# A change to a kernel

A Trainium2 kernel in Tile. Each change is traced through the code before it is run; then its result is given, and at the end why.

## The inputs

From the reference program:

~~~python
D_MODEL = 1024
BATCH = 1
SEQ = 512
DEPTH = 2
ROPE_THETA = 500000.0
EPS = 1e-6
NEG = -1e30
Q_BLOCK = 128
GROUP_WIDTH = D_MODEL // 4
D_MIX = 4 * GROUP_WIDTH
MLA_HEADS = 4
MLA_NOPE = 64
MLA_ROPE = 32
MLA_QK = MLA_NOPE + MLA_ROPE
MLA_V = GROUP_WIDTH // MLA_HEADS
MLA_Q_RANK = 256
MLA_KV_RANK = 128
CONV_WIDTH = 3
SG_CHUNK = 128
SG_GROUPS = 4
SG_GDIM = GROUP_WIDTH // SG_GROUPS
MOBA_HEADS = 4
MOBA_HD = GROUP_WIDTH // MOBA_HEADS
MOBA_ROT = MOBA_HD // 4
MOBA_BLOCK = 256
MOBA_TOPK = 3
SPLIT_SIZES = (
    MLA_Q_RANK, MLA_KV_RANK, MLA_ROPE, GROUP_WIDTH,
    GROUP_WIDTH, GROUP_WIDTH, GROUP_WIDTH, GROUP_WIDTH,
    GROUP_WIDTH, GROUP_WIDTH, GROUP_WIDTH,
    GROUP_WIDTH, GROUP_WIDTH, GROUP_WIDTH, GROUP_WIDTH,
)
D_IN = 3488
kernel_name = "hybrid_parallel_mla_conv_sgmlp_moba"
_drawn_inputs = setup_inputs
def setup_inputs(seed: int = 0) -> dict:
    key = jax.random.key(seed)
    ks = jax.random.split(key, 24)
    L, D, GW = DEPTH, D_MODEL, GROUP_WIDTH
    f32 = jnp.float32
    def nrm(k, shape, scale):
        return jax.random.normal(k, shape, f32) * scale
    def gain(k, shape):
        return 1.0 + 0.05 * jax.random.normal(k, shape, f32)
    x = jax.random.normal(ks[0], (BATCH, SEQ, D), f32)
    offset = jax.random.randint(ks[1], (BATCH, 1), 0, 4096, dtype=jnp.int32)
    positions = (offset + jnp.arange(SEQ, dtype=jnp.int32)[None, :]).astype(jnp.int32)
    return {
        "x": x,
        "positions": positions,
        "norm_g": gain(ks[2], (L, D)),
        "w_in": nrm(ks[3], (L, D, D_IN), D ** -0.5),
        "mla_q_norm_g": gain(ks[4], (L, MLA_Q_RANK)),
        "mla_w_uq": nrm(ks[5], (L, MLA_Q_RANK, MLA_HEADS * MLA_QK), MLA_Q_RANK ** -0.5),
        "mla_kv_norm_g": gain(ks[6], (L, MLA_KV_RANK)),
        "mla_w_ukv": nrm(ks[7], (L, MLA_KV_RANK, MLA_HEADS * (MLA_NOPE + MLA_V)), MLA_KV_RANK ** -0.5),
        "mla_q_g": gain(ks[8], (L, MLA_QK)),
        "mla_k_nope_g": gain(ks[9], (L, MLA_NOPE)),
        "mla_k_rope_g": gain(ks[10], (L, MLA_ROPE)),
        "conv_w": nrm(ks[11], (L, CONV_WIDTH, GW), CONV_WIDTH ** -0.5),
        "sg_ln_g": gain(ks[12], (L, GW)),
        "sg_ln_b": nrm(ks[13], (L, GW), 0.02),
        "sg_w": nrm(ks[14], (L, SG_GROUPS, SG_CHUNK, SG_CHUNK), SG_CHUNK ** -0.5),
        "sg_b": 1.0 + nrm(ks[15], (L, SG_GROUPS, SG_CHUNK), 0.1),
        "moba_q_g": gain(ks[16], (L, MOBA_HD)),
        "moba_k_g": gain(ks[17], (L, MOBA_HD)),
        "w_out": nrm(ks[18], (L, D_MIX, D), D_MIX ** -0.5),
    }
def setup_inputs(seed=0):
    import zlib
    import numpy as np
    out = dict(_drawn_inputs(seed))
    spreads = {}
    factors = {'mla_q_norm_g': 8.0,
     'mla_kv_norm_g': 8.0,
     'mla_q_g': 8.0,
     'mla_k_nope_g': 8.0,
     'mla_k_rope_g': 8.0,
     'sg_ln_g': 4.139,
     'sg_ln_b': 8.0,
     'moba_q_g': 8.0,
     'moba_k_g': 8.0}
    for name, (base, spread) in spreads.items():
        noise = np.random.default_rng([zlib.crc32(name.encode()), seed]).standard_normal(out[name].shape)
        drawn = base * np.exp(spread * noise) if base else spread * noise
        out[name] = __import__('jax').numpy.asarray(drawn.astype(out[name].dtype))
    for name, factor in factors.items():
        out[name] = (out[name] * factor).astype(out[name].dtype)
    return out
~~~

## The kernel

This version passes the check below. Parts that the changes do not touch are left out, as marked.

~~~python
from contextlib import ExitStack
import heapq
import math
import concourse.bass as bass
import concourse.tile as tile
from concourse import mybir
from concourse.masks import make_identity
from concourse._compat import with_exitstack
F32 = mybir.dt.float32
F32R = mybir.dt.float32r
I32 = mybir.dt.int32
AF = mybir.ActivationFunctionType
ALU = mybir.AluOpType
AX = mybir.AxisListType
P = 128
S = 512
NT = S // P
D = 1024
KT = D // P
DEPTH = 2
D_IN = 3488
GW = 256
EPS = 1e-6
# ... lines 24 to 32 stand in the diff
PAIRS = {}
LOPRIO = -5
ROPEB, ROPES = 400.0, 1500.0
EARLY = ('sq0', 'sq1', 'sq2')
YORDER, YCUT = (2, 3, 0, 1, 4, 6, 5, 7), 6
WORDER = (1, 0, 2, 3)
SEVEN = (0, 1)
STOK = (1,)
SPROD = ("p11", "p21", "p3", "p4", "p2", "p1", "p22")
SSUMS = {"p3": 0, "p2": 1, "p1": 2, "p22": 0}
SEQ1 = ['p11', 'ga0', 'p21', 'p3', 'ga1', 'p4', 'p2', 'ch0', 'p1', 'p22', 'cc0', 'gd0', 'gd1', 'su0', 'gc0', 'cb0', 'gb0', 'ch1', 'cc1', 'cb1', 'gb1', 'su1', 'gc1']
K0, K1, KK = (2, 3, 0, 1), (4, 5, 6, 7), (0, 2, 3, 1)
ZPROD = ("b11", "t3", "b21", "t4", "t2", "t1", "b22")
TS0 = 62000.0
TAIL = ((0, 256), (256, 512))
C_CQ, C_KV, C_GA, C_CH, C_CB, C_CC, C_GB = 0, 256, 416, 672, 928, 1184, 1440
C_SU, C_SV, C_GC, C_MQ, C_MK, C_MV, C_GD = 1696, 1952, 2208, 2464, 2720, 2976, 3232
def dram(ap, offset, pattern):
    return bass.AP(tensor=ap.tensor, offset=ap.offset + offset, ap=pattern)
def split_const(v, bits):
    e = math.floor(math.log2(abs(v))) + 1
    q = 2.0 ** (e - bits)
    a = round(v / q) * q
    return a, v - a
class Event:
    def __init__(self):
        self.t, self.waiters = None, []
class Order:
    def __init__(self):
        self.now = 0.0
        self.clk = {"A": 0.0, "V": 0.0, "G": 0.0, "D": 0.0}
        self.heap, self.seq = [], 0
        self.pe_end, self.fill_until, self.fill = 0.0, 0.0, None
    def spawn(self, gen, due=None, prio=0):
        heapq.heappush(self.heap, (self.now if due is None else due, prio, self.seq, gen))
        self.seq += 1
    def set(self, ev, t):
        ev.t = t
        for prio, gen in ev.waiters:
            self.spawn(gen, self.now, prio)
        ev.waiters = []
    def resume(self, prio, gen):
        try:
            w = next(gen)
        except StopIteration:
            return
        if isinstance(w, Event):
            if w.t is None:
                w.waiters.append((prio, gen))
            else:
                self.spawn(gen, self.now, prio)
        else:
            self.spawn(gen, w, prio)
    def run(self):
        while self.heap:
# ... lines 88 to 95 left out
class Slots:
    def __init__(self, order, n, make):
        self.o, self.make, self.free = order, make, [0.0] * n
        self.ev = []
    def get(self, ch, *a):
        if self.free:
            self.free.sort()
            t = self.free.pop(0)
        else:
            e = Event()
            self.ev.append(e)
            yield e
            t = e.slot
        ch.t = max(ch.t, t)
        return self.make(*a)
    def put(self, ch):
        if self.ev:
            e = self.ev.pop(0)
            e.slot = ch.t
            self.o.set(e, self.o.now)
        else:
            self.free.append(ch.t)
# ... lines 118 to 128 left out
class Chain:
    def __init__(self, o, t=None):
        self.o = o
        self.t = o.now if t is None else t
        self.pe_t = None
        self.slack, self.lazy = SLACK, False
    def _emit(self, e, cost, f, a, k):
        while max(self.t, self.o.clk[e] if self.lazy else 0.0) > self.o.now + self.slack:
# ... lines 137 to 150 left out
        return self._emit("G", 290 + 2.0 * free_size(a[0]), f, a, k)
    def pow(self, f, *a, **k):
        return self._emit("G", 400 + 165 * free_size(a[0]), f, a, k)
    def pe(self, cost, f, *a, **k):
        if self.t != self.pe_t:
            while self.t + PEMARGIN > self.o.now:
                yield self.t + PEMARGIN
        if self.o.now < self.o.fill_until:
            for _ in range(int((self.o.now - self.o.pe_end) * FILL / (430.0 if self.o.now < 9000.0 else 220.0))):
                self.o.fill()
        self.o.now += cost
        self.o.pe_end = self.o.now
        self.t = self.pe_t = self.o.now + PELAT
        f(*a, **k)
    def wait(self, ev):
        while ev.t is None:
            yield ev
        self.t = max(self.t, ev.t)
def cost(n):
    return max(n / 2.4, 107.0) + 2.0
@with_exitstack
def hybrid_trunk(ctx: ExitStack, tc: tile.TileContext, x, positions, norm_g, w_c, w_f, w_t, w_o, mla_q_norm_g,
                 mla_w_uq, mla_kv_norm_g, mla_w_ukv, mla_q_g, mla_k_nope_g, mla_k_rope_g, conv_w,
                 sg_ln_g, sg_ln_b, sg_w, sg_b, moba_q_g, moba_k_g, out):
    nc = tc.nc
    V, A, G, PE = nc.vector, nc.scalar, nc.gpsimd, nc.tensor
    cst = ctx.enter_context(tc.tile_pool(name="cst", bufs=1))
    lay = ctx.enter_context(tc.tile_pool(name="lay", bufs=1))
    big = ctx.enter_context(tc.tile_pool(name="big", bufs=1))
    rawp = ctx.enter_context(tc.tile_pool(name="rawp", bufs=NRAW))
    wsp = ctx.enter_context(tc.tile_pool(name="wsp", bufs=NW))
    t2p = ctx.enter_context(tc.tile_pool(name="t2p", bufs=NT2))
    wk = ctx.enter_context(tc.tile_pool(name="wk", bufs=1))
    v4p = ctx.enter_context(tc.tile_pool(name="v4p", bufs=4))
    tkp = ctx.enter_context(tc.tile_pool(name="tkp", bufs=2))
    pp = ctx.enter_context(tc.tile_pool(name="pp", bufs=1))
    sm = ctx.enter_context(tc.tile_pool(name="sm", bufs=8))
    ps = ctx.enter_context(tc.tile_pool(name="ps", bufs=1, space=bass.MemoryType.PSUM))
    dr = ctx.enter_context(tc.tile_pool(name="dr", bufs=1, space=bass.MemoryType.DRAM))
    ctx.enter_context(tc.manual_schedule())
    o = Order()
    def psum_slots(tag, n):
        return Slots(o, n, lambda name: ps.tile([P, S], F32, tag=tag, bufs=n, name=name))
    accS, trS, sS = psum_slots("acc", 3), psum_slots("tr", 2), psum_slots("s", 3)
    t2S = Slots(o, NT2, lambda name, dt=F32: t2p.tile([P, S], dt, tag="t2", name=name))
    v4S = Slots(o, 4, lambda name, shape, dt: v4p.tile(shape, dt, tag="v4", name=name))
    ydS = Slots(o, 2, lambda name, shape, dt: big.tile(shape, dt, tag="yd", bufs=2, name=name))
    tkS = Slots(o, 2, lambda name, d: tkp.tile([P, NT, 4, d], F32, tag="tk", name=name))
    hS = Slots(o, 2, lambda name: wk.tile([P, D], F32, tag="h", bufs=2, name=name))
    yaS = Slots(o, 1, lambda name: wk.tile([P, S], F32, tag="ya", name=name))
    obS = Slots(o, 1, lambda name: wk.tile([P, S], F32, tag="ob", name=name))
    zzS = Slots(o, 1, lambda name, dt=F32: wk.tile([P, S + 2], dt, tag="zz", name=name))
    def p_slots(tag, n, dt):
        return Slots(o, 1, lambda name: pp.tile([P, n], dt, tag=tag, name=name))
    pS = [p_slots(f"p{i}", (i + 1) * P, F32) for i in range(NT)]
# ... lines 206 to 214 stand in the diff
    def split_scaled(ch, hi, lo, src, g):
        if o.clk["V"] + 600.0 < o.clk["A"]:
            yield from ch.dve(V.tensor_scalar, hi, src, g, None, op0=ALU.mult)
        else:
            yield from ch.act(A.activation, hi, src, AF.Copy, scale=g)
        yield from ch.dve(V.scalar_tensor_tensor, lo, in0=src, scalar=g, in1=hi.bitcast(F32),
                          op0=ALU.mult, op1=ALU.subtract)
    def mm3(ch, n, dst, sh, sl, mh, ml, first, last, go_on=False, low=None):
        c = cost(n)
        k = dict(skip_group_check=True) if go_on else {}
        yield from ch.pe(c, PE.matmul, dst, sh, mh, start=first, stop=False, **k)
        yield from ch.pe(c, PE.matmul, dst, sh, ml, start=False, stop=False, **k)
        if low is not None:
            yield from ch.wait(low)
        yield from ch.pe(c, PE.matmul, dst, sl, mh, start=False, stop=last, **k)
    def dma(ch, nbytes, dst, src):
        o.clk["D"] = max(o.clk["D"], ch.t) + nbytes / 360.0
        nc.sync.dma_start(dst, src)
        ch.t = o.clk["D"] + 2000.0
    x1d = dr.tile([S, D], F32, name="x1d")
# ... lines 235 to 241 stand in the diff
            n = self.a * self.b
            return (self.hi[:, :n].rearrange("p (a b) -> p a b", a=self.a),
                    self.lo[:, :n].rearrange("p (a b) -> p a b", a=self.a))
    units, order = {}, []
    early = []
    def early_make(name):
        i = early.pop(0)
        return tuple(y[:, 2 * i:2 * i + 2, :].rearrange("p k n -> p (k n)") for y in (yTh, yTl))
    eS = Slots(o, 0, early_make)
    def early_put(ch):
        early[:] = [0, 1, 2]
        for _ in range(3):
            eS.put(ch)
    def add_unit(*a):
        u = Unit(*a)
        units[u.name] = u
        u.idx = len(order)
        order.append(u)
    tsum = {(l, n): dr.tile([2, P, 1024], F32, name=f"{n}_{l}") for l in SEVEN for n in ("t1", "t2", "t3", "t4")}
    tsum_ev = {(l, n, j): Event() for l, n in tsum for j in range(2)}
    ysc = {l: dr.tile([KT, P, S], F32, name=f"ysc_{l}") for l in SEVEN}
    def quad(l, n, j):
        return w_o[l, int(n[2]) - 1, (K0 if n[1] == "1" else K1)[2 * j] // 2]
    def z_src(l, n, j):
        return tsum[l, n][j] if n in ("t1", "t2", "t3", "t4") else quad(l, n, j)
    psum_w = {(l, n): dr.tile([2, P, 1024], F32, name=f"{n}_{l}") for l in STOK for n in ("p1", "p2", "p3", "p4")}
    tsum_ev.update({(l, n, j): Event() for l, n in psum_w for j in range(2)})
    def p_src(l, n, j):
        return psum_w[l, n][j] if len(n) == 2 else w_t[l, int(n[2]) - 1, 2 * int(n[1]) - 2 + j]
    def t_sums(*streams):
        gap = 4000.0 if len(streams) == 1 else 3000.0
        for i in range(3):
            steps = []
            for l, src, t, b in streams:
                for n, x, y in (((f"{t}1", f"{b}11", f"{b}12"), (f"{t}3", f"{b}12", f"{b}22")),
                                ((f"{t}2", f"{t}1", f"{b}22"),), ((f"{t}4", f"{t}2", f"{b}21"),))[i]:
                    steps += [(l, src, n, x, y, j) for j in range(2)]
            for l, src, n, x, _, j in steps:
                o.clk["D"] = max(o.clk["D"], o.now) + 1500.0
                nc.sync.dma_start(src(l, n, j), src(l, x, j))
                yield o.now + gap
            yield o.now + gap
            for l, src, n, _, y, j in steps:
                o.clk["G"] = max(o.clk["G"], o.now) + 1000.0
                nc.gpsimd.dma_start(src(l, n, j), src(l, y, j), accum_op=ALU.add, max_dma_last_dim=1024)
                o.set(tsum_ev[l, n, j], o.now + 10000.0)
                yield o.now + gap
            yield o.now + (8000.0 if len(streams) == 1 else 0.0)
    FEATS = ["ga0", "ga1", "ch0", "ch1", "cb0", "cb1", "cc0", "cc1", "gb0", "gb1", "su0", "su1",
             "gc0", "gc1", "gd0", "gd1"]
    TOKS = {"sq": ("sv", "mq"), "kv": ("mk", "mv")}
    SEQ = ["sq", "ga0", "ga1", "kv", "su0", "gc0", "ch0", "cc0", "gd0", "gd1",
           "cb0", "gb0", "ch1", "cc1", "cb1", "gb1", "su1", "gc1"]
    for l in range(DEPTH):
        for kq in range(4):
            add_unit(w_c[l, kq], 2, 416, f"c{kq}_{l}")
        add_unit(mla_w_uq[l], 2, 384, f"uq_{l}")
        add_unit(mla_w_ukv[l], 1, 512, f"ukv_{l}")
        for n in SEQ1 if l in STOK else SEQ:
            if n in SPROD:
                for j in range(2):
                    add_unit(p_src(l, n, j), 2, 512, f"{n}{j}_{l}")
            elif n in TOKS:
                for kq in range(4):
                    add_unit(w_t[l, list(TOKS).index(n), kq], 2, 512, f"{n}{kq}_{l}")
            else:
                add_unit(w_f[l, FEATS.index(n)], 8, P, f"{n}_{l}")
        if l in SEVEN:
            for n in ZPROD:
                for j in range(2):
                    add_unit(z_src(l, n, j), 2, 512, f"{n}{j}_{l}")
            continue
        for half in range(2):
            for kq in WORDER:
                add_unit(w_o[l, half, kq], 2, 512, f"wo{half}{kq}_{l}")
# ... lines 317 to 334 stand in the diff
            n = u.a * u.b
            if u.name == "c0_0":
                for i in range(2):
                    sl = slice(i * n // 2, (i + 1) * n // 2)
                    ch = Chain(o)
                    dma(ch, P * n * 2, u.raw[:, sl], u.src[:, sl])
                    o.set(u.landed[i], ch.t)
                    if i == 0:
                        load_xk(1, 2)
            else:
                dma(ch, P * n * 4, u.raw[:, :n], u.src)
            o.set(u.loaded, ch.t)
            for e in LOAD_HOOKS.pop(u.name, ()):
                e()
            yield o.now
    def split_units(i0, i1):
        for u in order[i0:i1]:
# ... lines 352 to 372 stand in the diff
                    g = pcol[:, c:c + 1]
                if o.clk["V"] + 600.0 < o.clk["A"] and u.idx > 3 or u.idx == 0 and i == 0:
                    if g is None:
                        yield from c2.dve_fast(V.tensor_copy, hi, raw)
                    else:
# ... lines 378 to 406 stand in the diff
    def shared(slots, n):
        left = [n]
        def put(ch):
            left[0] -= 1
            if left[0] == 0:
                slots.put(ch)
        return put
    nhalf = cst.tile([P, 4], F32, name="nhalf")
    G.memset(nhalf, -0.5)
    ident = cst.tile([P, P], F32, name="ident")
    make_identity(nc, ident)
    maskb = cst.tile([P, S], F32, name="maskb")
    cosT = cst.tile([P, NT, 16], F32, name="cosT")
    sinT = cst.tile([P, NT, 16], F32, name="sinT")
    yTh = big.tile([P, KT - 2, S], F32R, name="yTh")
    yTl = big.tile([P, KT - 2, S], F32R, name="yTl")
    G.memset(maskb, 0.0)
    G.affine_select(out=maskb[:, 384:512], in_=maskb[:, 384:512], pattern=[[-1, P]], base=0,
                    channel_multiplier=1, compare_op=ALU.is_ge, fill=BIG)
    junk = cst.tile([P, GW], F32, name="junk")
    pg = cst.tile([P, NT + KT], F32, name="pg")
    posf, gcol = pg[:, 0:NT], pg[:, NT:]
    inv = cst.tile([P, 16], F32, name="inv")
    nc.scalar.dma_start(junk[0:NT, 0:P].bitcast(I32), dram(positions, 0, [[P, NT], [1, P]]))
    nc.scalar.dma_start(junk[NT:NT + KT, P:2 * P], dram(norm_g, 0, [[P, KT], [1, P]]))
    G.tensor_copy(junk[0:NT, P:2 * P], junk[0:NT, 0:P].bitcast(I32))
    for i in range(16):
        G.memset(inv[:, i:i + 1], THETA ** (-i * 2.0 / 32))
    one_box = run_now(zzS.get(Chain(o), "ones", F32R))
    coef = one_box[0][:, 256:272].bitcast(F32).rearrange("p (f i) -> p f i", f=2)
    zz_put = shared(zzS, 2)
    for i in range(8):
        G.memset(coef[:, 0, i:i + 1], (-1.0) ** (8 - i) / math.factorial(16 - 2 * i))
        if i < 7:
            G.memset(coef[:, 1, i:i + 1], (-1.0) ** (7 - i) / math.factorial(15 - 2 * i))
    rope_ev = Event()
    def rope_tables():
        ch = Chain(o)
        sc = yield from t2S.get(ch, "rope_scratch")
        def carve(i):
            return sc[:, i * 64:(i + 1) * 64].rearrange("p (t i) -> p t i", t=NT)
        ang, z, cp, sp = (carve(i) for i in range(4))
        kk = [carve(4 + i) for i in range(3)]
        tmp = carve(7)
        both = sc[:, 2 * 64:4 * 64].rearrange("p (f x) -> p f x", f=2)
        zz2 = sc[:, 64:2 * 64].unsqueeze(1).to_broadcast([P, 2, 64])
        ch.slack = ROPES
        def ready():
            while max(o.clk["G"], ch.t) > o.now + ROPES:
                yield max(o.clk["G"], ch.t) - ROPES
        def dv(f, *a, **k):
            yield from ready()
            yield from ch.pool(getattr(G, f), *a, **k)
        def stt(out, in0, c, in1, op0, op1):
            yield from dv("tensor_scalar", tmp, in0, c, None, op0=op0)
# ... lines 462 to 466 left out
        for k, m in zip(kk, (2.0 ** 22, 2.0 ** 11, 1.0)):
# ... lines 468 to 473 left out
            r1.append((k, cb))
            r2.append((k, cc))
# ... lines 476 to 506 left out
        ch = Chain(o, COLT)
# ... lines 508 to 520 left out
    class Layer:
        def last(self, n, ch):
            self.got[n].append(ch.t)
            ch.t = max(self.got[n])
            return len(self.got[n]) < NT
    def load_norm_gain(L):
        ch = Chain(o)
        L.ng = []
        for c in (0, 512):
            g = yield from t2S.get(ch, f"ng{c}_{L.l}")
            dma(ch, P * 2048, g, dram(norm_g, L.l * D + c, [[0, P], [1, 512]]))
            L.ng.append(g)
# ... lines 533 to 552 left out
    for l in range(DEPTH):
# ... lines 554 to 561 left out
        L.got = {n: [] for n in ("q", "k", "mq", "mk")}
# ... lines 563 to 590 left out
        layers.append(L)
# ... lines 592 to 598 left out
    rh_box, rh_put = [], shared(hS, 14)
# ... lines 600 to 603 left out
        ch = Chain(o)
# ... lines 605 to 610 left out
        ch = Chain(o)
# ... lines 612 to 618 left out
    def x_parts(k, tp, t0):
        L, ch = layers[0], Chain(o, t0)
        if k // 4 not in L.h:
            L.h[k // 4] = [big.tile([P, 4, S], F32R, tag=f"h{x}{k // 4}", name=f"hT{x}{k // 4}_0") for x in "hl"]
        hi, lo = hk(L, k)
        g = gcol[:, k:k + 1]
        yield from ch.act(A.activation, hi, tp, AF.Copy, scale=g)
        o.set(xhi[k], ch.t)
        yield from ch.dve(V.scalar_tensor_tensor, lo, in0=tp, scalar=g, in1=hi.bitcast(F32),
# ... lines 628 to 631 left out
        ch = Chain(o)
# ... lines 633 to 646 left out
        c2 = Chain(o, max(t0, ROWT))
        yield from pow_rstd(c2, xv[:, RR, :], xv[:, RV, :], NT)
        o.set(r_ev, c2.t)
    def x_row():
        ch = Chain(o)
# ... lines 652 to 660 left out
        rh_box.append((yield from hS.get(ch, "rh")))
# ... lines 662 to 668 left out
    def pre_norm(L, t, xx, t0, release):
        ch = Chain(o, t0)
# ... lines 671 to 674 left out
        h = yield from hS.get(ch, f"h{t}_{L.l}")
        hput = shared(hS, 2)
        tps = []
        for c in range(2):
            sl = slice(c * 512, (c + 1) * 512)
            yield from ch.dve(V.scalar_tensor_tensor, h[:, sl], in0=xx[:, sl], scalar=s1[:, 3:4], in1=L.ng[c],
                              op0=ALU.mult, op1=ALU.mult)
            tps.append(ch.t)
# ... lines 683 to 686 left out
        def half(c):
# ... lines 688 to 697 left out
            hi, lo = (z[:, :, t * P:(t + 1) * P] for z in L.h[c])
            src = tp.rearrange("p (k n) -> p k n", k=4)
            yield from c2.act(A.activation, hi, src, AF.Copy)
            o.set(L.hTh[t][c], c2.t)
            yield from c2.dve(V.tensor_tensor, lo, src, hi.bitcast(F32), op=ALU.subtract)
# ... lines 703 to 706 left out
        for c in range(2):
            o.spawn(half(c))
# ... lines 709 to 714 left out
    def h_copy(ch, L, i, quadrant, tp):
        slots = H_BUF[quadrant][i]
        z = (yield from slots.get(ch, f"a{quadrant}{i}"))[:, 0:512]
        z = z.bitcast(F32)
        yield from ch.act(A.activation, z, tp, AF.Copy)
        L.f32[quadrant, i] = (z, slots)
        o.set(L.q_ev[quadrant, i], ch.t)
    def h_sums(L, i):
        ch = Chain(o)
        ch.lazy = True
        f = L.f32
        for n, in0, in1, dst in (("p1", "21", "22", "22"), ("p3", "11", "21", "21"), ("p2", "11", "22", "11"),
# ... lines 727 to 729 left out
            z, slots = f[dst, i]
# ... lines 731 to 734 left out
            elif n == "p22":
                for m, q in (("p2", "11"), ("p22", "12")):
                    o.spawn(sum_split(L, m, i, *f[q, i], ch.t), None, 5)
    def sum_split(L, n, i, src, slots, t0):
        ch = Chain(o, t0)
# ... lines 740 to 743 left out
        while n not in L.want and max(o.clk["A"], o.clk["V"]) > o.now + WSLACK:
            yield o.now + 100.0
        ch.t = max(ch.t, o.now)
        yield from split2(ch, *(z[:, :, i * P:(i + 1) * P] for z in p_sum(L, n)), src.rearrange("p (k n) -> p k n", k=4))
        slots.put(ch)
        o.set(L.ps[n][i], ch.t)
    def hk(L, k):
        hi, lo = L.h[k // 4]
        return hi[:, k % 4, :], lo[:, k % 4, :]
    def rope(ch, x, nd, cb, sb, name):
        tab = yield from t2S.get(ch, f"rb{name}")
        x1, x2 = x[..., 0:nd], x[..., nd:2 * nd]
        shape = list(x1.shape)
# ... lines 757 to 766 left out
    def head_means(ch, L, n, t, z):
        w = z.shape[2]
        while max(ch.t, o.clk["A"]) > o.now + SLACK:
# ... lines 770 to 776 left out
        yield from ch.act(A.activation, sq, z, AF.Square, scale=w ** -0.5)
# ... lines 778 to 795 left out
        ch = Chain(o, t0)
# ... lines 797 to 823 left out
    def low_chain(L, t, a, t0, slots):
        ch = Chain(o, t0)
        l = L.l
        done = shared(slots, 2)
# ... lines 828 to 855 left out
        if L.up_left == 0:
            units[f"uq_{l}"].slots.put(ch)
            units[f"ukv_{l}"].slots.put(ch)
        yield from kv_chain(L, t, kv_ps, ch.t)
    def q_chain(L, t, q_ps, t0):
        ch = Chain(o, t0)
        l = L.l
        if not L.QK_taken:
            L.QK_taken = True
            L.Q = yield from tkS.get(ch, f"Q{l}", 96)
            L.K = yield from tkS.get(ch, f"K{l}", 96)
# ... lines 867 to 871 left out
        ch.lazy = True
# ... lines 873 to 877 left out
        c2 = Chain(o, ch.t)
        c2.lazy = True
        yield from head_rstd(c2, L, "q", L.e2[:, :, 0])
        x = Q[:, :, :, 64:96]
        yield from ch.dve(V.tensor_tensor, x, x, L.gq.unsqueeze(1).unsqueeze(1).to_broadcast([P, NT, 4, 32]), op=ALU.mult)
# ... lines 883 to 886 left out
        ch = Chain(o, t0)
# ... lines 888 to 906 left out
        ch = Chain(o, tk)
        ch.lazy = True
# ... lines 909 to 917 left out
        ch = Chain(o, t0)
# ... lines 919 to 931 left out
        c2 = Chain(o, ch.t)
        yield from ch.dve(V.scalar_tensor_tensor, v, in0=a[:, 0:256], scalar=mv[:, 0:1], in1=L.lg,
                          op0=ALU.subtract, op1=ALU.mult)
# ... lines 935 to 940 left out
        ch.t = max(ch.t, c2.t)
        yield from ch.dve(V.scalar_tensor_tensor, v, in0=v, scalar=mv[:, 2:3], in1=L.lb,
                          op0=ALU.mult, op1=ALU.add)
# ... lines 944 to 946 left out
    def mix_chain(L):
        ch = Chain(o)
# ... lines 949 to 964 left out
        L.mix = (yield from hS.get(ch, f"mix{l}")).rearrange("p (n g d) -> p n g d", n=NT, g=4)
# ... lines 966 to 992 left out
        yield from ch.act(A.activation, th, a, AF.Tanh, scale=0.5)
        yield from ch.dve(V.scalar_tensor_tensor, th, in0=th, scalar=1.0, in1=a, op0=ALU.add, op1=ALU.mult)
        accS.put(ch)
        return th
    def y_tiles(L, kt):
        hi, lo = (yTh, yTl) if kt < 6 else L.yD
        return hi[:, kt % 6, :], lo[:, kt % 6, :]
    def put_y(ch, L, kt, yv):
        if kt == 6:
            L.yD = []
            for i in range(2):
                L.yD.append((yield from ydS.get(ch, f"yD{i}_{L.l}", [P, 2, S], F32R)))
# ... lines 1005 to 1018 left out
    def s_chain(L, kk, own, t0):
        ch = Chain(o, t0)
        kts = (K0[kk],) if own is not None else (K0[kk], K1[kk])
# ... lines 1022 to 1024 left out
        if own is None:
            yield from ch.wait(L.hT_free)
        w = []
        for kt in kts:
            w.append((yield from t2S.get(ch, f"ys{kt}_{L.l}")))
            c2 = Chain(o, ch.t)
            dma(c2, P * 2048, w[-1], ysc[L.l][kt])
        a, b = w if own is None else (w[0], own)
        ch.t = max(ch.t, c2.t)
# ... lines 1034 to 1036 left out
        c2 = Chain(o, ch.t)
# ... lines 1038 to 1054 left out
    def su_chain(j):
        def f(L, a, t0):
# ... lines 1057 to 1064 left out
            if j == 1:
                hS.put(ch)
# ... lines 1067 to 1073 left out
        yield from ch.dve(V.scalar_tensor_tensor, yv, in0=yv, scalar=0.5 if L.l else 1.0, in1=tg, op0=ALU.mult, op1=ALU.mult)
# ... lines 1075 to 1167 left out
        ch = Chain(o, t0)
# ... lines 1169 to 1186 left out
    def soft_chain(H, qt, s, t0):
        ch = Chain(o, t0)
        n = (qt + 1) * P
        pr = yield from pS[qt].get(ch, f"p{H.name}{qt}")
        if H.mn is None:
            H.mn = sm.tile([P, 3, NT], F32, tag="mn", bufs=4, name=f"mn{H.name}")
        mn = [H.mn[:, i, qt:qt + 1] for i in range(3)]
        yield from ch.wait(H.rs_ev)
        yield from ch.dve(V.tensor_tensor_reduce, out=pr, in0=s[:, :n], in1=maskb[:, S - n:S],
                          scale=H.rs[:, qt, H.h:H.h + 1],
                          scalar=BIG, op0=ALU.add, op1=ALU.min, accum_out=mn[0])
        sS.put(ch)
        yield from ch.act(A.activation, pr, pr, AF.Exp, scale=-1.0, bias=mn[0], accum_out=mn[1])
        H.exps.append(ch.t)
# ... lines 1201 to 1236 left out
        ch = Chain(o)
# ... lines 1238 to 1272 left out
    def tsplit(ch, parts, tp):
        for hi, lo, src in parts(tp):
            yield from split2(ch, hi, lo, src)
# ... lines 1276 to 1301 left out
    def mla_heads(L):
# ... lines 1303 to 1307 left out
        def prep(H):
            H.prep_ev = [Event(), Event()]
            H.op = [None, None]
            def part(i, src):
# ... lines 1312 to 1315 left out
                if H.h == 3:
                    tkS.put(ch)
                hi = yield from t2S.get(ch, f"hi{i}{H.name}", F32R)
                lo = yield from t2S.get(ch, f"lo{i}{H.name}", F32R)
                if i == 0:
                    yield from split2(ch, hi[:96], lo[:96], tp[:96])
                else:
                    yield from split_scaled(ch, hi[:96], lo[:96], tp[:96], pcol[0:96, 6 + L.l:7 + L.l])
                trS.put(ch)
                H.op[i] = (hi, lo)
# ... lines 1326 to 1393 left out
        ch = Chain(o)
# ... lines 1395 to 1400 left out
    def out_chain(L, half, t, a, t0, c0=0, c1=512):
        ch = Chain(o, t0)
        l = L.l
        yield from ch.wait(L.xr[t])
        cols = slice(half * 512 + c0, half * 512 + c1)
        yield from ch.dve(V.tensor_tensor, L.x[t][:, cols], a[:, c0:c1], L.x[t][:, cols], op=ALU.add)
        if l < DEPTH - 1:
            yield from square_half(ch, layers[l + 1], t, half, a, L.x[t])
# ... lines 1409 to 1411 left out
        elif half == 1:
# ... lines 1413 to 1419 left out
        ch = Chain(o)
        yield from ch.wait(L.b_ev[1][1])
        load_params(layers[L.l + 1])
    def row_done(L, t, half, t0, junk_):
        l = L.l
        cols = slice(half * 512, half * 512 + 512)
# ... lines 1426 to 1428 left out
        ch = Chain(o, t0)
        yield from square_half(ch, layers[l + 1], t, half, junk_, L.x[t])
# ... lines 1431 to 1438 left out
    def z_out(L, n, i, a, t0, ev, put, c0=0, c1=512):
        ch = Chain(o, t0)
        for t, half, op, done in {"t3": ((2 + i, 1, ALU.subtract, False),), "b21": ((i, 0, ALU.add, True),),
# ... lines 1442 to 1445 left out
            xx = L.x[t][:, half * 512 + c0:half * 512 + c1]
            k = dict(in0=xx, in1=a[:, c0:c1]) if op == ALU.subtract else dict(in0=a[:, c0:c1], in1=xx)
            yield from ch.dve(V.tensor_tensor, out=xx, op=op, **k)
            if done and (c0, c1) != (0, 512):
                nc.sync.dma_start(out[0, t * P:(t + 1) * P, half * 512 + c0:half * 512 + c1], xx)
            elif done:
                if n == "t2":
                    yield from ch.wait(L.s4[i])
                if n in ("t1", "t2") and L.l < DEPTH - 1:
                    junk_ = yield from trS.get(ch, f"jk{t}{half}")
                else:
                    junk_ = a
                yield from row_done(L, t, half, ch.t, junk_)
# ... lines 1459 to 1461 left out
        if n == "t4":
            o.set(L.s4[i], ch.t)
        if put:
            put(ch)
    def main():
        m = Chain(o)
        def tok(L, n, width, t, dst, k0=0, k1=KT):
            for k in range(k0, k1):
                low = L.hT[t][k // 4] if n == "c" and k % 4 == 0 else None
                if low is not None:
                    yield from m.wait(L.hTh[t][k // 4])
                wh, wlo = yield from unit(m, f"{n}{k // 2}_{L.l}", k % 2)
                hh, hl = hk(L, k)
                yield from mm3(m, width, dst, hh[:, t * P:(t + 1) * P], hl[:, t * P:(t + 1) * P],
                               wh[:, k % 2, :], wlo[:, k % 2, :], k == 0, k == KT - 1, low=low)
                if t == (L.torder[-1] if n == "c" else NT - 1) and k % 2 == 1:
                    done_unit(f"{n}{k // 2}_{L.l}")
                yield o.now
        def c_first(L):
            home = [accS, accS, accS, sS]
            a, us = [], {}
            for t in range(NT):
                a.append((yield from home[t].get(m, f"cq{t}_0")))
            def part(k, t, i):
                (hh, hl), (wh, wl) = hk(L, k), us[k]
                sl = slice(t * P, (t + 1) * P)
                yield from m.pe(cost(416), PE.matmul, a[t][:, 0:416], (hl if i == 2 else hh)[:, sl],
                                wl if i == 1 else wh, start=k == 0 and i == 0, stop=k == KT - 1 and i == 2)
            def ready(k, i):
                u = units[f"c{k // 2}_0"]
                for v in order[u.idx:u.idx + AHEAD]:
                    v.wanted = True
                yield from m.wait((xhi[k], u.half[k % 2], xlo[k])[i])
                if i == 0:
                    yield from m.wait(u.high[k % 2])
                    us[k] = [z[:, k % 2, :] for z in u.view()]
            yield from x_transpose(0)
            for k in range(KSPLIT):
                for i in range(3):
                    yield from ready(k, i)
                    for t in range(NT):
                        yield from part(k, t, i)
                    if i == 0 or i == 1 and k + 1 == KSPLIT:
                        yield from x_transpose(k + 1 + i)
                    yield o.now
                if k % 2 == 1:
                    done_unit(f"c{k // 2}_0")
            for t, k in ((0, 6), (1, 6), (0, 7), (1, 7), (2, 6), (2, 7), (3, 6), (3, 7)):
                for i in range(3):
                    if t == 0:
                        yield from ready(k, i)
                    yield from part(k, t, i)
                yield o.now
                if k == KT - 1:
                    o.spawn(low_chain(L, t, a[t], o.now + PELAT, home[t]))
# ... lines 1517 to 1524 stand in the diff
            L.want.update(SPROD[:SPROD.index(n) + 2])
            for i in range(2):
                b = {"p11": "z", "p21": "z", "p3": "x", "p4": "x"}.get(n, "y") + str(i)
                ev = st["ev"][n, i] = Event()
                if n in ("p11", "p3", "p2"):
                    bank[b] = yield from (sS if n == "p11" else accS).get(m, f"p{b}_{l}")
                else:
                    yield from m.wait(st["ev"][{"p21": "p11", "p4": "p3", "p1": "p2", "p22": "p1"}[n], i])
                a = bank[b]
                if n in SSUMS:
                    yield from m.wait(L.ps[n][i])
                for x, kk in enumerate(range(4)):
                    wh, wlo = yield from unit(m, f"{n}{kk // 2}_{l}", kk % 2)
                    if n in SSUMS:
                        hh, hl = (z[:, kk, i * P:(i + 1) * P] for z in p_sum(L, n))
                    else:
                        t = i + (2 if n == "p4" else 0)
                        hh, hl = (z[:, t * P:(t + 1) * P] for z in hk(L, kk + (0 if n == "p11" else 4)))
                    first = n in ("p11", "p3", "p2")
                    yield from mm3(m, 512, a, hh, hl, wh[:, kk % 2, :], wlo[:, kk % 2, :], first and x == 0, x == 3,
                                   not first)
                    if i == 1 and x % 2 == 1:
                        done_unit(f"{n}{kk // 2}_{l}")
                    yield o.now
                o.spawn(p_out(L, n, i, a, st, o.now + PELAT, ev))
            if n == "p3":
                o.set(L.p3_done, o.now)
            if n == "p2":
                o.set(L.mix_go, o.now)
            if n == "p4":
                o.set(L.mla_go, o.now)
            if n == "p22":
                o.set(L.st_done, o.now)
        def p_out(L, n, i, a, st, t0, ev):
            ch = Chain(o, t0)
            l = L.l
            f = st["f32"]
            if n == "p11":
                f["p1", i] = (yield from t2S.get(ch, f"pz{i}_{l}"))
                yield from ch.act(A.activation, f["p1", i], a, AF.Copy)
            elif n == "p3":
                f["x", i] = yield from t2S.get(ch, f"x7{i}_{l}")
                yield from ch.act(A.activation, f["x", i], a, AF.Copy)
            elif n == "p4":
                f["c", i] = yield from t2S.get(ch, f"c21{i}_{l}")
                yield from ch.act(A.activation, f["c", i], a, AF.Copy)
                accS.put(ch)
            elif n == "p21":
                users(L, "sq", i, a, ch.t, sS)
            elif n == "p2":
                yield from ch.dve(V.tensor_tensor, a, a, f["p1", i], op=ALU.subtract)
                t2S.put(ch)
                yield from ch.wait(st["ev"]["p4", i])
                c = f["c", i]
                yield from ch.dve(V.tensor_tensor, c, c, a, op=ALU.subtract)
                users(L, "sq", 2 + i, c, ch.t, t2S)
            elif n == "p1":
# ... lines 1582 to 1587 left out
        def users(L, n, t, a, t0, slots):
            put = shared(slots, 2)
            for i, nm in enumerate(TOKS[n]):
                o.spawn(fns[nm](L, t, a[:, i * 256:(i + 1) * 256], t0, put))
        def seven(L):
# ... lines 1593 to 1606 left out
            def prod(n, i, a, first, c0=0, c1=512):
                for x, kk in enumerate(KK):
                    wh, wlo = yield from unit(m, f"{n}{kk // 2}_{l}", kk % 2)
                    yh, yl, ev = left(n, kk, i)
                    yield from m.wait(ev)
                    yield from mm3(m, c1 - c0, a[:, c0:c1], yh, yl, wh[:, kk % 2, c0:c1], wlo[:, kk % 2, c0:c1],
# ... lines 1613 to 1623 left out
            for n in ZPROD:
# ... lines 1625 to 1656 left out
        for L in layers:
# ... lines 1658 to 1679 left out
            for n in SEQ1 if L.stok else SEQ:
                if n in SPROD:
# ... lines 1682 to 1686 left out
                elif n in TOKS:
# ... lines 1688 to 1706 left out
                else:
                    a = yield from accS.get(m, f"{n}_{l}")
                    for k in range(KT):
                        wh, wlo = yield from unit(m, f"{n}_{l}", k // 4)
                        yield from mm3(m, S, a, wh[:, k, :], wlo[:, k, :], *hk(L, k),
# ... lines 1712 to 1720 left out
            for half in range(0 if L.seven else 2):
                us = {}
                def part(t, a, i0, i1, c0=0, c1=512):
                    for i in range(i0, i1):
                        k = YORDER[i]
                        yield from m.wait(L.y[k])
                        if k // 2 not in us:
                            us[k // 2] = yield from unit(m, f"wo{half}{k // 2}_{l}")
                        wh, wlo = us[k // 2]
                        yh, yl = y_tiles(L, k)
                        yield from mm3(m, c1 - c0, a[:, c0:c1], yh[:, t * P:(t + 1) * P], yl[:, t * P:(t + 1) * P],
                                       wh[:, k % 2, c0:c1], wlo[:, k % 2, c0:c1], i == 0, i == KT - 1)
                        if t == NT - 1 and c1 == 512 and all(x // 2 != k // 2 for x in YORDER[i + 1:]):
                            done_unit(f"wo{half}{k // 2}_{l}")
                        yield o.now
                acc = {}
                for group, cut in (((0, 1, 2), YCUT), ((3,), 0)) if half == 0 else (((t,), 0) for t in range(NT)):
                    for i0, i1 in ((0, cut), (cut, KT)):
                        for t in group:
                            if i0 == i1:
                                continue
                            if i0 == 0:
                                acc[t] = yield from accS.get(m, f"o{half}{t}_{l}")
                            if (l, half, t) == (DEPTH - 1, 1, NT - 1):
                                for c0, c1 in TAIL:
                                    yield from part(t, acc[t], i0, i1, c0, c1)
                                    o.spawn(out_chain(L, half, t, acc[t], o.now + PELAT, c0, c1))
                                    if c1 < 512:
                                        acc[t] = yield from accS.get(m, f"o{half}{t}{c1}_{l}")
                                continue
                            yield from part(t, acc[t], i0, i1)
                            if i1 == KT:
                                o.spawn(out_chain(L, half, t, acc[t], o.now + PELAT))
                    if half == 0 and group[0] == 0 and l + 1 < DEPTH:
# ... lines 1755 to 1762 left out
    def start():
# ... lines 1764 to 1787 left out
        LOAD_HOOKS["c2_0"] = (lambda: load_xk(6, 8),)
        prow.append((yield from t2S.get(cw, "prow")))
        G.memset(prow[0][0:14, 0:P], 1.0)
        LOAD_HOOKS["ukv_0"] = (load_rows,)
# ... lines 1792 to 1794 left out
        for u in order[:10]:
            u.wanted = True
        o.spawn(load_units(), None, 4)
        o.spawn(split_units(0, 4), None, LOPRIO)
# ... lines 1799 to 1806 left out
def _lay_out(inputs):
    import numpy as np
    d = dict(inputs)
    w_in, w_out = d.pop("w_in"), d.pop("w_out")
# ... lines 1811 to 1826 left out
_OUTS = [((1, 512, 1024), 'float32')]
def kernel(**inputs):
# ... lines 1829 to 1836 left out
    for name in _INS:
        a = _np.ascontiguousarray(inputs[name])
        arrays[f"in_{name}_dram"] = a
        args.append(nc.dram_tensor(f"in_{name}_dram", a.shape, _mybir.dt.from_np(a.dtype), kind="ExternalInput").ap())
    for i, (shape, dtype) in enumerate(_OUTS):
        dt = _mybir.dt.from_np(_np.dtype(dtype))
        args.append(nc.dram_tensor(f"out_{i}_dram", shape, dt, kind="ExternalOutput").ap())
# ... lines 1844 to 1846 left out
    got = tuple(r.results[0][f"out_{i}_dram"] for i in range(len(_OUTS)))
    return got[0]
~~~

## The check

Each version is built for the chip and then run in the instruction-level simulator with its race detector on. The run must end, and the outputs must be finite and agree with the reference within bounds. A version can fail by a data race, a semaphore race, a deadlock, NaN or inf, wrong values, a read of memory that it has not written, or a refusal by the build. The simulator fills memory that was never written with NaN and refuses most reads of bytes that still belong to an earlier tile. Tile gives a tile its slot at its first write; tiles of one tag take their slots in the order in which the code first writes them, while other ready work may be reordered; a deadlock over slots is found when the kernel is built.

## Change 1, to the kernel above

~~~diff
--- before.py
+++ after.py
@@ -24,9 +24,9 @@
 BIG = 1e30
 THETA = 500000.0
 TWO_PI = 6.283185307179586
-NRAW, NW, NT2 = 2, 6, 11
+NRAW, NW, NT2 = 8, 6, 11
 WSLACK = 0.0
-AHEAD, URGENT, VSLACK = 4, 2, 300.0
+AHEAD, URGENT, VSLACK, WHOLE, WHOLET = 4, 2, 300.0, 99, 50000.0
 NWARM, FILL, FILLEND = 6, 0.9, 15000.0
 MIXT, MIXLAG, ROWT, COLT = 42000.0, 2000.0, 36000.0, 17500.0
 KSPLIT, HMEAN = 6, 0.0
@@ -206,9 +206,9 @@
     phS = [p_slots(f"ph{i}", (NT - i) * P, F32R) for i in range(NT)]
     plS = [p_slots(f"pl{i}", (NT - i) * P, F32R) for i in range(NT)]
     H_BUF = {"21": (pS[3], obS), "22": (phS[0], plS[0]), "11": (yaS, zzS), "12": (t2S, t2S)}
-    rawS = Slots(o, NRAW, lambda name: rawp.tile([P, 1024], F32, tag="raw", name=f"raw_{name}"))
-    wS = Slots(o, NW, lambda name: (wsp.tile([P, 1024], F32R, tag="whi", name=f"whi_{name}"),
-                                    wsp.tile([P, 1024], F32R, tag="wlo", name=f"wlo_{name}")))
+    rawS = Slots(o, NRAW, lambda name: name)
+    tags = list(range(NRAW))
+    wS = Slots(o, NW, lambda name: wsp.tile([P, 1024], F32R, tag="whi", name=f"whi_{name}"))
     def split2(ch, hi, lo, src):
         yield from ch.act(A.activation, hi, src, AF.Copy)
         yield from ch.dve(V.tensor_tensor, lo, src, hi.bitcast(F32), op=ALU.subtract)
@@ -235,7 +235,7 @@
     class Unit:
         def __init__(self, src, a, b, name):
             self.src, self.a, self.b, self.name = src, a, b, name
-            self.loaded, self.ready, self.wanted = Event(), Event(), False
+            self.loaded, self.got, self.wanted = Event(), Event(), False
             self.half, self.high, self.landed = ([Event(), Event()] for _ in range(3))
             self.slots = eS if name[:-2] in EARLY else wS
         def view(self):
@@ -317,18 +317,10 @@
     def load_units():
         for u in order:
             ch = Chain(o)
-            u.raw_slots = rawS
-            if u.name in ("uq_0", "ukv_0"):
-                u.raw_slots = hS
-                u.raw = yield from hS.get(ch, f"raw_{u.name}")
-            elif u.name[:-3] in SPROD and u.name[-3] == "1":
-                u.raw_slots = hS
-                u.raw = yield from hS.get(ch, f"raw_{u.name}")
-            elif u.name in ("c2_0", "c3_0") or u.name[:-3] in ZPROD and u.name[-3] == "1":
-                u.raw_slots = tkS
-                u.raw = (yield from tkS.get(ch, f"raw_{u.name}", 96)).rearrange("p a b c -> p (a b c)")
-            else:
-                u.raw = yield from rawS.get(ch, u.name)
+            yield from rawS.get(ch, u.name)
+            u.tag = tags.pop(0)
+            u.raw = rawp.tile([P, 1024], F32, tag=f"raw{u.tag}", bufs=1, name=f"raw_{u.name}")
+            o.set(u.got, ch.t)
             key = (int(u.name[-1]), u.name[:-3], ord(u.name[-3]) - 48)
             if key in tsum_ev:
                 yield from ch.wait(tsum_ev[key])
@@ -352,21 +344,29 @@
             ch = Chain(o)
             if u.name != "c0_0":
                 yield from ch.wait(u.loaded)
-            u.hi, u.lo = yield from u.slots.get(ch, u.name)
+            yield from ch.wait(u.got)
+            if u.slots is eS:
+                u.hi, u.lo = yield from eS.get(ch, u.name)
+            else:
+                u.hi, u.lo = (yield from wS.get(ch, u.name)), None
             n = u.a * u.b
             gain = {"uq": 2 * int(u.name[-1]), "ukv": 4 + int(u.name[-1])}.get(u.name[:-2])
             if gain is not None:
                 yield from ch.wait(pc_ev)
-            for i in range(2):
+            parts = [0, 1]
+            while parts:
+                i = parts[0]
                 if u.name == "c0_0":
                     yield from ch.wait(u.landed[i])
                 while ch.t > o.now + SLACK:
                     yield ch.t - SLACK
                 while not u.wanted and max(o.clk["A"], o.clk["V"]) > o.now + WSLACK:
                     yield o.now + 100.0
-                sl = slice(i * n // 2, (i + 1) * n // 2)
+                ids = parts if i == 0 and gain is None and u.idx > at[0] + WHOLE and o.now > WHOLET else parts[:1]
+                parts = parts[len(ids):]
+                sl = slice(i * n // 2, (i + len(ids)) * n // 2)
                 c2 = Chain(o, max(o.now, ch.t))
-                hi, lo, raw = u.hi[:, sl], u.lo[:, sl], u.raw[:, sl]
+                hi, lo, raw = u.hi[:, sl], u.lo and u.lo[:, sl], u.raw[:, sl]
                 g = None
                 if gain is not None:
                     c = gain + (i if u.a == 2 else 0)
@@ -378,29 +378,37 @@
                         yield from c2.dve(V.tensor_scalar, hi, raw, g, None, op0=ALU.mult)
                 else:
                     yield from c2.act(A.activation, hi, raw, AF.Copy, scale=1.0 if g is None else g)
-                o.set(u.high[i], c2.t)
-                o.spawn(low_half(u, i, c2, lo, raw, hi, g), None, LOPRIO if u.idx < 4 else 5)
+                for j in ids:
+                    o.set(u.high[j], c2.t)
+                o.spawn(low_part(u, ids, c2, lo, raw, hi, g, sl), None, LOPRIO if u.idx < 4 else 5)
                 ch.t = max(ch.t, c2.t - LAT)
-    def low_half(u, i, ch, lo, raw, hi, g):
+    def low_part(u, ids, ch, lo, raw, hi, g, sl):
         while o.clk["V"] > o.now + VSLACK and u.idx > at[0] + URGENT:
             yield o.now + 100.0
         ch.t = max(ch.t, o.now)
+        if u.lo is None:
+            u.lo = rawp.tile([P, 1024], F32R, tag=f"raw{u.tag}", bufs=1, name=f"wlo_{u.name}")
+        if lo is None:
+            lo = u.lo[:, sl]
         if g is None:
             yield from ch.dve(V.tensor_tensor, lo, raw, hi.bitcast(F32), op=ALU.subtract)
         else:
             yield from ch.dve(V.scalar_tensor_tensor, lo, in0=raw, scalar=g, in1=hi.bitcast(F32),
                               op0=ALU.mult, op1=ALU.subtract)
-        o.set(u.half[i], ch.t)
-        if u.half[1 - i].t is not None:
-            ch.t = max(ch.t, u.half[1 - i].t)
-            u.raw_slots.put(ch)
-            o.set(u.ready, ch.t)
+        for j in ids:
+            o.set(u.half[j], ch.t)
+        if None not in (u.half[0].t, u.half[1].t):
+            ch.t = max(u.half[0].t, u.half[1].t)
+            if u.slots is eS:
+                rawS.put(ch)
+                tags.append(u.tag)
     def unit(ch, name, half=None):
         u = units[name]
         at[0] = max(at[0], u.idx)
         for v in order[u.idx:u.idx + AHEAD]:
             v.wanted = True
-        yield from ch.wait(u.ready if half is None else u.half[half])
+        for e in u.half if half is None else u.half[half:half + 1]:
+            yield from ch.wait(e)
         return u.view()
     LOAD_HOOKS = {}
     at = [0]
@@ -1517,8 +1525,10 @@
             for k in range(KSPLIT // 2, KT // 2):
                 done_unit(f"c{k}_0")
         def done_unit(name):
-            if units[name].slots is not eS:
-                units[name].slots.put(m)
+            if units[name].slots is wS:
+                wS.put(m)
+                rawS.put(m)
+                tags.append(units[name].tag)
         def product(L, n, st):
             l = L.l
             bank = st["bank"]
~~~

### Trace

1. Hunks in order.
 - Constants: NRAW goes 2 to 8; WHOLE=99 and WHOLET=50000 are added.
 - Slot makers: `rawS` now hands out only a name. A `tags` list 0..7 is added. `wS` makes only a "whi" tile.
 - Unit: `ready` is removed and `got` is added.
 - `load_units`: every unit takes a raw tag `raw{k}` with bufs=1. The borrowed hS and tkS buffers are dropped.
 - `split_units`: waits on `got`, allows lo to be None, and merges parts through `ids`.
 - `low_half` becomes `low_part`, which makes `u.lo` as a second tile of tag `raw{u.tag}`, bufs=1. The early release of raw remains only for eS units.
 - `unit`: waits on the two half events in place of `ready`.
 - `done_unit`: puts wS, rawS and the tag back.

2. Does the space still fit? A [128,1024] fp32 tile takes 4096 bytes per partition. Before: 2 raw plus 6 whi plus 6 lo = 14 tiles, 57,344 bytes. After: 8 raw tags at bufs=1 plus 6 whi = 14 tiles, 57,344 bytes. The sum is unchanged, so space closes.

3. Can two units hold one tag? `rawS.get` has 8 tokens and `tags.pop(0)` takes one name for each.
 - In `done_unit` the order is `rawS.put(m)` and then `tags.append(...)`. A waiter woken by put goes through `o.set`, `spawn` and the heap, so it resumes only after the append has run.
 - In `low_part` for eS units the same order holds, with no yield between.
 - The ninth unit therefore always finds a name, and a name is in the list only when no unit holds it.

4. Do the generators starve? The first units are c0..c3 (tags 0-3), uq (4), ukv (5), sq0 (6), sq1 (7). `sq0` to `sq2` are eS units and return their token once both halves are done; the c units return theirs in `c_first`. A product or output pass holds at most four weight units, and wS holds six. Loading, splitting and use follow the list order. No starvation shows in the printed lines.

5. Is `u.lo` set before each reader?
 - `unit` waits on `u.half`, which is set after `u.lo` is made. That path closes.
 - `c_first.ready` at i == 0 waits only for xhi and `u.high[k % 2]`, then calls `u.view()`, which evaluates `self.lo[:, :n]`. `u.lo` is None until `low_part` passes its opening loop.
 - For c0..c2 the loop condition `u.idx > at[0] + URGENT` is 2 > 2 at most, hence false. The spawn has priority LOPRIO = -5 at the same time, ahead of the main generator if that one has priority 0.
 - For c3, 3 > 2 is true, so the generator may idle while the Vector clock is over 300 ahead. A None at k = 6 is conceivable, but it depends on modelled clocks that the printed lines do not fix. It stays possible only.

6. The new tile pair, for the first unit c0_0, tag 0, bufs=1.
 - `u.raw = rawp.tile([P, 1024], F32, tag=f"raw{u.tag}", bufs=1, ...)`. Its first write is the DMA of columns 0:416 (n = 832). It takes the only slot of tag raw0.
 - Part 0: the copy to hi reads raw[:, 0:416].
 - `low_part` then makes `u.lo = rawp.tile([P, 1024], F32R, tag=f"raw{u.tag}", bufs=1, ...)`. This is a different tile object on the same single slot.
 - Its first write is `ch.dve(V.tensor_tensor, lo, raw, hi.bitcast(F32), op=ALU.subtract)`. That one instruction writes `u.lo` and reads `u.raw`.

7. Can that instruction obtain its slot? `u.lo` gets a slot at its first write, so the subtract must wait until raw0 is free. Raw0 is free when `u.raw` is released, and a tile's release depends on all of its accessors. The subtract is one of those accessors. It needs the slot in order to run, and the slot needs it to have run: a cycle of one instruction.

8. Does a second accessor enlarge the cycle? Part 1's hi copy and part 1's subtract read `u.raw[:, 416:832]`. Both are also accessors, and part 1's subtract writes `u.lo` too, which has no slot. For c0_0 the second DMA half into raw is another. Merging both parts by `ids` would not break the cycle either: idx > at[0] + 99 is demanded, and even a merged subtract reads raw while first writing lo.

9. Could the overlay count as an in-place operation? In-place work would need one tile viewed under another dtype, such as a bitcast of `u.raw`. Here `rawp.tile` is called again with bufs=1, so two lifetimes compete for one slot. The element-wise overlap itself is same-address on the Vector engine, reading fp32 and writing a 4-byte dtype, so it would be harmless if the slot were shared. The doubt is the allocation. `manual_schedule` appears in the kernel, and no printed line shows that it loosens the release rule.

10. Do eS units meet this? Their `u.lo` comes from `early_make`, so `u.lo is None` is false and raw has its own lifetime. Only wS units meet it, and c0_0 is the first of those.

11. Other places. The `unit` loop over `u.half` waits for both events when half is None, equal to the removed `ready`. `parts = parts[len(ids):]` with parts [0,1] and ids [0] gives [1], and sl runs 0:n/2 then n/2:n. The `high` events are set per id. These close. Dropping hS and tkS as raw sources removes only extra users of those slots.

12. Weighing. The forecast is a deadlock over slots at the build: c0_0's low part needs the slot that its own source still holds, on any schedule. The c3 `view()` before `u.lo` is second and only possible. What remains uncertain is how the manual schedule treats a successor tile first written by the predecessor's reader; if it allows the overlay, the rest traces clean apart from the c3 question.

Verdict before the run: it deadlocks (chance of passing: 27 in 100).

### Result

The version deadlocked.

~~~text
DeadlockException: Deadlock detected!
Tile wlo_c0_0_247 (needed by I-249, InstTensorTensor from kernel.py::140) is waiting for a slot of tag 'raw0' of pool 'rawp' (bufs=1); all of that tag's slots are held by raw_c0_0_189.
If the tiles on a line above must be live at the same time, raise bufs= for their tag or give some of them another tag.
  line 1854, in kernel: with _tile.TileContext(nc) as tc:
~~~

## Trying a fix

Steps 6 and 7 found it: I-249 writes `wlo_c0_0_247` while reading `raw_c0_0_189`, sole holder of `raw0`. One tile under two dtypes must serve both. It also settles step 5's None. A second slip: `low_chain` frees `uq` and `ukv` without returning raw token and tag.

~~~diff
--- before.py
+++ after.py
@@ -320,5 +320,6 @@
             yield from rawS.get(ch, u.name)
             u.tag = tags.pop(0)
-            u.raw = rawp.tile([P, 1024], F32, tag=f"raw{u.tag}", bufs=1, name=f"raw_{u.name}")
+            u.pair = rawp.tile([P, 1024], F32R, tag=f"raw{u.tag}", bufs=1, name=f"raw_{u.name}")
+            u.raw = u.pair[:, :].bitcast(F32)
             o.set(u.got, ch.t)
             key = (int(u.name[-1]), u.name[:-3], ord(u.name[-3]) - 48)
@@ -349,5 +350,5 @@
                 u.hi, u.lo = yield from eS.get(ch, u.name)
             else:
-                u.hi, u.lo = (yield from wS.get(ch, u.name)), None
+                u.hi, u.lo = (yield from wS.get(ch, u.name)), u.pair
             n = u.a * u.b
             gain = {"uq": 2 * int(u.name[-1]), "ukv": 4 + int(u.name[-1])}.get(u.name[:-2])
@@ -367,5 +368,5 @@
                 sl = slice(i * n // 2, (i + len(ids)) * n // 2)
                 c2 = Chain(o, max(o.now, ch.t))
-                hi, lo, raw = u.hi[:, sl], u.lo and u.lo[:, sl], u.raw[:, sl]
+                hi, lo, raw = u.hi[:, sl], u.lo[:, sl], u.raw[:, sl]
                 g = None
                 if gain is not None:
@@ -387,8 +388,4 @@
             yield o.now + 100.0
         ch.t = max(ch.t, o.now)
-        if u.lo is None:
-            u.lo = rawp.tile([P, 1024], F32R, tag=f"raw{u.tag}", bufs=1, name=f"wlo_{u.name}")
-        if lo is None:
-            lo = u.lo[:, sl]
         if g is None:
             yield from ch.dve(V.tensor_tensor, lo, raw, hi.bitcast(F32), op=ALU.subtract)
@@ -863,6 +860,8 @@
         L.up_left -= 1
         if L.up_left == 0:
-            units[f"uq_{l}"].slots.put(ch)
-            units[f"ukv_{l}"].slots.put(ch)
+            for n in ("uq", "ukv"):
+                units[f"{n}_{l}"].slots.put(ch)
+                rawS.put(ch)
+                tags.append(units[f"{n}_{l}"].tag)
         yield from kv_chain(L, t, kv_ps, ch.t)
     def q_chain(L, t, q_ps, t0):
~~~

The subtract now reads and writes one tile at equal addresses, after the high copy of the same columns has been emitted, so it needs no new slot. Space stays at fourteen 4096-byte tiles. Returning two tokens per layer restores all eight. The main risk is a build rule about float32r matmul operands whose tile was first filled as fp32 by a DMA; a left-out line that still uses the old raw fields is another. Chance of passing: 72 in 100.

The patched version was refused by the build.

~~~text
DOES NOT COMPILE: [INTERNAL_ERROR] [NCC_INLA001] Unhandled exception with message: === BIR verification failed ===
Reason: Instruction output is consumed by FP32r matmult I-271 but is not rounded to FP32r
Instruction: I-190
Opcode: DMACopy
Instruction Source: (DMACopy: I-190)Source Kernel "kernel:"File "kernel.py",line 232
Output index: 0
Argument AP:
Access Pattern: [[1024,128],[1,416]]
Offset: 0
Memory Location: {raw_c0_0_189}@SB<0,89984>(128x4096)#Internal DebugInfo: <raw_c0_0_189||[128, 1024]>
[cut]
~~~

### A second try, on top of the first

The slot deadlock is gone, but the first patch fell short: another rule now refuses its single tile. The verifier names DMACopy I-190, pattern `[[1024,128],[1,416]]` at offset 0 of `raw_c0_0_189`, as an output consumed by FP32r matmult I-271 without rounding. That is the first half load of c0, 832 / 2 = 416 columns. The matmul reads the low part from the same location because `u.lo` became `u.pair`. A cast in the DMA would not suit the Sync queue, and this try gives raw and low part separate tiles, both live during the subtract. Seven unit tokens plus one spare supply that within the same eight slots: each unit owns one slot, and the unit being split borrows the eighth until both subtracts are emitted. The spare is taken after the `pc_ev` wait, so its holder waits on no later unit.

~~~diff
--- before.py
+++ after.py
@@ -207,6 +207,6 @@
     plS = [p_slots(f"pl{i}", (NT - i) * P, F32R) for i in range(NT)]
     H_BUF = {"21": (pS[3], obS), "22": (phS[0], plS[0]), "11": (yaS, zzS), "12": (t2S, t2S)}
-    rawS = Slots(o, NRAW, lambda name: name)
-    tags = list(range(NRAW))
+    rawS = Slots(o, NRAW - 1, lambda name: rawp.tile([P, 1024], F32, tag="raw", name=f"raw_{name}"))
+    loS = Slots(o, 1, lambda name: rawp.tile([P, 1024], F32R, tag="raw", name=f"wlo_{name}"))
     wS = Slots(o, NW, lambda name: wsp.tile([P, 1024], F32R, tag="whi", name=f"whi_{name}"))
     def split2(ch, hi, lo, src):
@@ -318,8 +318,5 @@
         for u in order:
             ch = Chain(o)
-            yield from rawS.get(ch, u.name)
-            u.tag = tags.pop(0)
-            u.pair = rawp.tile([P, 1024], F32R, tag=f"raw{u.tag}", bufs=1, name=f"raw_{u.name}")
-            u.raw = u.pair[:, :].bitcast(F32)
+            u.raw = yield from rawS.get(ch, u.name)
             o.set(u.got, ch.t)
             key = (int(u.name[-1]), u.name[:-3], ord(u.name[-3]) - 48)
@@ -350,9 +347,11 @@
                 u.hi, u.lo = yield from eS.get(ch, u.name)
             else:
-                u.hi, u.lo = (yield from wS.get(ch, u.name)), u.pair
+                u.hi = yield from wS.get(ch, u.name)
             n = u.a * u.b
             gain = {"uq": 2 * int(u.name[-1]), "ukv": 4 + int(u.name[-1])}.get(u.name[:-2])
             if gain is not None:
                 yield from ch.wait(pc_ev)
+            if u.slots is wS:
+                u.lo = yield from loS.get(ch, u.name)
             parts = [0, 1]
             while parts:
@@ -397,7 +396,5 @@
         if None not in (u.half[0].t, u.half[1].t):
             ch.t = max(u.half[0].t, u.half[1].t)
-            if u.slots is eS:
-                rawS.put(ch)
-                tags.append(u.tag)
+            (rawS if u.slots is eS else loS).put(ch)
     def unit(ch, name, half=None):
         u = units[name]
@@ -863,5 +860,4 @@
                 units[f"{n}_{l}"].slots.put(ch)
                 rawS.put(ch)
-                tags.append(units[f"{n}_{l}"].tag)
         yield from kv_chain(L, t, kv_ps, ch.t)
     def q_chain(L, t, q_ps, t0):
@@ -1528,5 +1524,4 @@
                 wS.put(m)
                 rawS.put(m)
-                tags.append(units[name].tag)
         def product(L, n, st):
             l = L.l
~~~

Matmuls now read low tiles written only by the Vector subtract as float32r, and no DMA writes those tiles. Live tiles of tag raw number at most 7 + 1 = 8, so space stays at fourteen 4096-byte tiles. At most six units hold whi, below seven tokens, so loading can advance. The risks are altered emission order from the spare, with a latent race or wait in left-out code, and a release there that bypasses `done_unit`. Chance of passing: 73 in 100.

The patched version passed the check.

The run confirms that the build meets neither the slot deadlock nor the FP32r refusal and that the simulator's check passes; the patched version was not run on a chip. The patch cures the fault. It gives up the overlay of low part on raw bytes, one unit of load lead (seven tokens for eight) and the emission of a wS unit's high copies while an earlier wS unit's subtracts are still to be emitted. No run tested the `low_chain` hunk alone.

## Why change 1 failed

A tile gets its slot at its first write, and the slot must be free by then; a slot stays held until the old tile's last use has run. Here the subtract that first writes the low tile is itself a use of the raw tile. That rule is the build's settled behaviour. Before the change, lo came from tag "wlo" and raw from other slots.

The first try met a second rule, from the verifier's message: an output that an FP32r matmul consumes must be rounded to FP32r. A DMA that fills raw fp32 into the tile that later holds the low part breaks it, even though the subtract rounds afterwards. Separate tiles, each with a slot of its own during the subtract, satisfy both rules.

On a chip. The build stops while the instructions are being ordered, so no program exists and nothing reaches a chip.

The trace in hindsight. Steps 6 and 7 decided it, and both hold.

Step 9's doubt, whether `manual_schedule` loosens the release, is settled: it does not here. Its thought of one tile under two dtypes was tried and met the FP32r rule. Step 5's doubt about c3 raised no error in the failing version; the patched version sets `u.lo` before `high`, so lacks it.

Step 4 names no return for uq and ukv. The printed `low_chain` lines gave back only their wS slots, a leak of two tokens a layer that no run showed to matter.

To carry over. When a change makes a new tile on a tag whose slots are all held, to reuse a predecessor's bytes, check whether the instruction that first writes the new tile also reads the old one, or whether some use of the old one can run only after that write; if so, the slot can never be freed for it. A spare slot for the time in which both are live removes the cycle. Merging the two into one tile helps only if every writer of that tile also suits its later consumers.
